# A change to a kernel

A Trainium2 kernel in raw Bass. Each change is traced through the code before it is run; then its result is given, and at the end why.

## The inputs

From the reference program:

~~~python
D_MODEL = 1024
BATCH = 1
SEQ = 1024
DEPTH = 1
PLE_DIM = 256
N_HEADS = 16
N_KV_HEADS = 2
HEAD_DIM = 64
GROUP = N_HEADS // N_KV_HEADS
ATTN_WIDTH = N_HEADS * HEAD_DIM
KV_WIDTH = N_KV_HEADS * HEAD_DIM
CONV_WIDTH = D_MODEL
CONV_KERNEL = 31
WINDOW = 128
BLOCK = 128
ROPE_DIM = HEAD_DIM // 4
ROPE_THETA = 500000.0
N_BRANCH = 2
EPS = 1e-6
MAX_POS_OFFSET = 1024
COL_SIZES = (CONV_WIDTH, CONV_WIDTH, CONV_WIDTH,
             ATTN_WIDTH, KV_WIDTH, KV_WIDTH, ATTN_WIDTH,
             D_MODEL, D_MODEL)
IN_WIDTH = sum(COL_SIZES)
kernel_name = "hybrid_conformer_conv_swa_sink_gated_merge"
_drawn_inputs = setup_inputs
def setup_inputs(seed: int = 0) -> dict:
    key = jax.random.key(seed)
    ks = jax.random.split(key, 20)
    f32 = jnp.float32
    x = jax.random.normal(ks[0], (BATCH, SEQ, D_MODEL), f32)
    p = jax.random.normal(ks[1], (DEPTH, BATCH, SEQ, PLE_DIM), f32)
    offsets = jax.random.randint(ks[2], (BATCH, 1), 0, MAX_POS_OFFSET, dtype=jnp.int32)
    positions = offsets + jnp.arange(SEQ, dtype=jnp.int32)[None, :]
    w_in = jax.random.normal(ks[3], (DEPTH, D_MODEL, IN_WIDTH), f32) * D_MODEL ** -0.5
    ln_pre = 1.0 + 0.05 * jax.random.normal(ks[4], (DEPTH, D_MODEL), f32)
    ln_post = 1.0 + 0.05 * jax.random.normal(ks[5], (DEPTH, D_MODEL), f32)
    w_dw = jax.random.normal(ks[6], (DEPTH, CONV_KERNEL, CONV_WIDTH), f32) * CONV_KERNEL ** -0.5
    b_dw = 0.02 * jax.random.normal(ks[7], (DEPTH, CONV_WIDTH), f32)
    conv_ln_g = 1.0 + 0.05 * jax.random.normal(ks[8], (DEPTH, CONV_WIDTH), f32)
    conv_ln_b = 0.02 * jax.random.normal(ks[9], (DEPTH, CONV_WIDTH), f32)
    w_pw = jax.random.normal(ks[10], (DEPTH, CONV_WIDTH, CONV_WIDTH), f32) * CONV_WIDTH ** -0.5
    sinks = 0.5 * jax.random.normal(ks[11], (DEPTH, N_HEADS), f32)
    w_br_conv = jax.random.normal(ks[12], (DEPTH, CONV_WIDTH, D_MODEL), f32) * CONV_WIDTH ** -0.5
    w_br_attn = jax.random.normal(ks[13], (DEPTH, ATTN_WIDTH, D_MODEL), f32) * ATTN_WIDTH ** -0.5
    w_out = jax.random.normal(ks[14], (DEPTH, D_MODEL, D_MODEL), f32) * D_MODEL ** -0.5
    w_ple_gate = jax.random.normal(ks[15], (DEPTH, D_MODEL, D_MODEL), f32) * D_MODEL ** -0.5
    w_ple_proj = jax.random.normal(ks[16], (DEPTH, PLE_DIM, D_MODEL), f32) * PLE_DIM ** -0.5
    return {"x": x, "p": p, "positions": positions, "w_in": w_in, "ln_pre": ln_pre,
            "ln_post": ln_post, "w_dw": w_dw, "b_dw": b_dw, "conv_ln_g": conv_ln_g,
            "conv_ln_b": conv_ln_b, "w_pw": w_pw, "sinks": sinks, "w_br_conv": w_br_conv,
            "w_br_attn": w_br_attn, "w_out": w_out, "w_ple_gate": w_ple_gate,
            "w_ple_proj": w_ple_proj}
def setup_inputs(seed=0):
    import zlib
    import numpy as np
    out = dict(_drawn_inputs(seed))
    spreads = {}
    factors = {'conv_ln_b': 4.323, 'sinks': 8.0}
    for name, (base, spread) in spreads.items():
        noise = np.random.default_rng([zlib.crc32(name.encode()), seed]).standard_normal(out[name].shape)
        drawn = base * np.exp(spread * noise) if base else spread * noise
        out[name] = __import__('jax').numpy.asarray(drawn.astype(out[name].dtype))
    for name, factor in factors.items():
        out[name] = (out[name] * factor).astype(out[name].dtype)
    return out
~~~

## The kernel

This version passes the check below. Parts that the changes do not touch are left out, as marked.

~~~python
from contextlib import ExitStack
import concourse.bass as bass
from concourse import mybir
F32 = mybir.dt.float32
F32R = mybir.dt.float32r
I32 = mybir.dt.int32
U32 = mybir.dt.uint32
ALU = mybir.AluOpType
ACT = mybir.ActivationFunctionType
AX_X = mybir.AxisListType.X
P = 128
D = 1024
S = 1024
KT = D // P
HALF = 512
# ... lines 16 to 18 left out
HEADS = 16
NB = S // P
HD = 64
EPS = 1e-6
SCALE = HD ** -0.5
NEG = -3.0e38
# ... lines 25 to 29 left out
C0 = 42
D0 = 50
# ... lines 32 to 38 left out
PLE_STEPS = 2
# ... lines 40 to 44 left out
def build(nc, dram):
    with ExitStack() as ctx:
        def sem(name):
            return ctx.enter_context(nc.semaphore(name))
        KB = 1024
        start = (nc.sbuf_base + 31) // 32 * 32
        RA, RB, RC, RD, RE = (start + 32 * KB * j for j in range(5))
        W = start + 160 * KB
        G = W + 24 * KB
        def at(name, shape, dt, offset):
            return nc.alloc_sbuf_tensor_at(name, [P] + shape, dt, offset=offset)
        h_hi = at("h_hi", [KT, S], F32R, RA)
        h_lo = at("h_lo", [KT, S], F32R, RB)
        ple_out = at("ple_out", [KT, S], F32, RB)
        conv = at("conv", [KT, S], F32, RC)
        qo = at("qo", [KT, S], F32, RD)
        p_raw = at("p_raw", [PLE_KT, S], F32, RD)
        p_hi = at("p_hi", [PLE_KT, S], F32R, RD + 8 * KB)
        p_lo = at("p_lo", [PLE_KT, S], F32R, RD + 16 * KB)
        u_size = (4 * (PAD + S) + 31) // 32 * 32
        u = [at(f"u{j}", [PAD + S], F32, RD + 32 * KB - u_size * (2 - j)) for j in range(2)]
        kdup = at("kdup", [2, S], F32, RE)
        vkeys = at("vkeys", [NB, P], F32, RE + 8 * KB)
        cos_t = at("cos_t", [S], F32, RE + 12 * KB)
        sin_t = at("sin_t", [S], F32, RE + 16 * KB)
# ... lines 70 to 80 stand in the diff
        c_hi = at("c_hi", [KT, S], F32R, RB)
        c_lo = at("c_lo", [KT, S], F32R, RC)
        y_hi = at("y_hi", [KT, S], F32R, RE)
        y_lo = at("y_lo", [KT, S], F32R, RD)
        m_hi = at("m_hi", [KT, S], F32R, RB)
        m_lo = at("m_lo", [KT, S], F32R, RA)
        wout = at("wout", [KT, S], F32, RC)
        x1_hi = at("x1_hi", [KT, S], F32R, RE)
# ... lines 89 to 91 left out
        w_hi = at("w_hi", [2, KT * P], F32R, W + 8 * KB)
        w_lo = at("w_lo", [2, KT * P], F32R, W + 16 * KB)
        tanh_t = at("tanh_t", [S], F32, G)
        diag = at("diag", [NB, P], F32, G)
        diag_ln = at("diag_ln", [NB, P], F32, G + 4 * KB)
        tanh_h = at("tanh_h", [HALF], F32, G + 2 * KB)
        ring_h = at("ring_h", [2, 2, HALF], F32, G + 4 * KB)
# ... lines 99 to 105 stand in the diff
        upper = at("upper", [P], F32, G + 21 * KB)
        upper_q = at("upper_q", [P], F32, G + 21 * KB + 512)
        cols = at("cols", [NCOL], F32, G + 22 * KB)
        small = G + 22 * KB + 4 * ((NCOL + 7) // 8 * 8)
        names = {}
        for name, n in (("half_g", KT), ("half_b", KT), ("mean_sq", 8), ("rstd", 8), ("expo", 8), ("sinks", 16),
                        ("smax", 16), ("nmax", 16), ("esink", 16), ("denom", 16), ("rden", 16)):
# ... lines 113 to 115 left out
        sinks, smax, nmax, esink, denom, rden = (names[n] for n in ("sinks", "smax", "nmax", "esink", "denom", "rden"))
        assert small <= nc.sbuf_usable_end
        psg = ctx.enter_context(nc.psum_tensor("psg", [P, 2, S], F32))
        psb = ctx.enter_context(nc.psum_tensor("psb", [P, 4, HALF], F32))
# ... lines 120 to 125 left out
        w_lo_ready = sem("w_lo_ready")
        tile_done = sem("tile_done")
        ps_free = [sem("ps_free0"), sem("ps_free1")]
        spilled = [sem("spilled0"), sem("spilled1")]
        ple_spilled = [sem(f"ple_spilled{k}") for k in range(KT)]
        gate_loaded = [sem("gate_loaded0"), sem("gate_loaded1")]
        tanh_ready = sem("tanh_ready")
# ... lines 133 to 149 left out
        bcast_done = sem("bcast_done")
        full_ready = sem("full_ready")
        hi_ready = sem("hi_ready")
        lo_ready = sem("lo_ready")
        conv_done = sem("conv_done")
# ... lines 155 to 162 stand in the diff
        rope_done = sem("rope_done")
        k_dup = sem("k_dup")
        v_turned = sem("v_turned")
        v_ready = sem("v_ready")
        scores_done = sem("scores_done")
        cur_copied = sem("cur_copied")
        prev_used = sem("prev_used")
        max_ready = sem("max_ready")
# ... lines 171 to 177 stand in the diff
        ln_tanh = sem("ln_tanh")
        ln_full = sem("ln_full")
        out_ready = sem("out_ready")
        stored = sem("stored")
        XT, PT, WALL, COLS, CONST, POS, SINKS, OUT = (dram[n] for n in (
# ... lines 183 to 190 stand in the diff
            def __init__(self, eng, s):
                self.eng, self.s, self.base, self.n = eng, s, 0, 0
            def step(self, ins):
                ins.then_inc(self.s, 1)
                self.n += 1
            def wait(self):
                self.eng.wait_ge(self.s, self.base + self.n)
            def enter(self, i, per, first=0):
                self.before, self.per = self.base + self.n, per
                self.base, self.n = (i - first) * per + self.before, 0
            def leave(self, times):
                assert self.n == self.per, (self.n, self.per)
                self.base, self.n = self.before + self.per * times, 0
# ... lines 204 to 209 left out
        def _(sp):
            def load_weights(step, slot, need=None):
                if need is not None:
                    sp.wait_ge(w_lo_ready, need)
                sp.dma_start(w_raw[:, slot, :], WALL[:, step, :]).then_inc(w_loaded[slot], 16)
# ... lines 215 to 222 left out
            sp.dma_start(ident[:], CONST[:, 0, :]).then_inc(consts_loaded, 16)
            sp.dma_start(cols[:], COLS).then_inc(consts_loaded, 16)
            sp.dma_start(upper[:], CONST[:, 1, :]).then_inc(consts_loaded, 16)
            sp.dma_start(upper_q[:], CONST[:, 2, :]).then_inc(consts_loaded, 16)
            sp.dma_start(sinks[:], SINKS).then_inc(consts_loaded, 16)
# ... lines 228 to 242 left out
        def _(pe):
            def product(slot, rhs_hi, rhs_lo, ready=None, kts=KT, wslot=0, wk=0, halves=(0, 1), beside=None):
                for k in range(kts):
# ... lines 246 to 250 left out
                    for n, (w, r) in enumerate(passes):
                        for h in halves:
                            mm = nc.tensor.matmul(psg[:, slot, h * HALF:(h + 1) * HALF],
# ... lines 254 to 257 left out
            def first_pair():
                order = [(0, 0)] + [(slot, k - slot) for k in range(1, KT - 2) for slot in range(2)]
                order += [(0, KT - 2), (0, KT - 1)] + [(1, k) for k in range(KT - 3, KT)]
                for slot, k in order:
# ... lines 262 to 266 left out
                    for n, (w, r) in enumerate(((w_hi, h_hi), (w_lo, h_hi), (w_hi, h_lo))):
                        for h in range(2):
                            mm = nc.tensor.matmul(psg[:, slot, h * HALF:(h + 1) * HALF], w[:, slot, k * P:(k + 1) * P],
# ... lines 270 to 273 left out
            def tile(a2, j, rhs_hi, rhs_lo, ready=None, halves=(0, 1), beside=None):
                pe.wait_ge(w_lo_ready, a2 * 2 + (j + PLE_STEPS + 1))
                pe.wait_ge(ps_free[j], a2 + 4)
                product(j, rhs_hi, rhs_lo, ready, wslot=j, halves=halves, beside=beside)
# ... lines 278 to 291 left out
            def mean_square(ready, count, blocks=range(NB)):
                pe.wait_ge(ready, count)
                for c in blocks:
                    mm = nc.tensor.matmul(psb[:, 2, c:c + 1], sums[:, c * P:(c + 1) * P], ones[:, 0:1],
                                          start=True, stop=True)
                mm.then_inc(msq_done, 1)
            def broadcast(n, banks=(0, 1), source=diag):
                pe.wait_ge(diag_ready, n)
                dg = source[:].rearrange("p c q -> p (c q)")
                for h, bank in enumerate(banks):
                    mm = nc.tensor.matmul(psb[:, bank, :], ones[:], dg[:, h * HALF:(h + 1) * HALF], start=True, stop=True)
                mm.then_inc(bcast_done, 1)
# ... lines 304 to 306 left out
            for t in range(KT):
                if t % 4 == 0:
                    pe.wait_ge(w_lo_ready, t // 4 + 1)
                if t >= 2:
                    pe.wait_ge(ps_free[t % 2], t // 2)
                product(t % 2, p_hi, p_lo, kts=PLE_KT, wslot=t // 4, wk=(t % 4) * PLE_KT,
                        beside=p_tile_ready if t == 0 else None)
# ... lines 314 to 318 left out
            pairs(A0 + 2, Q0, h_hi, h_lo)
            def turn_values(k):
                if k != 1:
                    return
                pe.wait_ge(ps_free[1], 4 + V_TILE // 2 + 1)
                for c in range(NB):
                    mm = nc.tensor.transpose(psb[:, 2 + c // 4, (c % 4) * P:(c % 4 + 1) * P], v_t[:, c * P:(c + 1) * P], ident[:])
                mm.then_inc(v_turned, 1)
# ... lines 327 to 416 stand in the diff
            tile(D0 // 2 + 3, 1, h_hi, h_lo, beside=lambda k: broadcast(2, source=diag_ln) if k == 1 else None)
            pairs(E0, F0, o_hi, o_lo, KT)
            pairs(F0, G0, c_hi, c_lo, 2 * KT)
            pairs(G0, H0, y_hi, y_lo, 3 * KT)
# ... lines 421 to 428 left out
        def _(pool):
            own = Chain(pool, pool_own)
            nc.gpsimd.memset(ones[:], 1.0).then_inc(init_done, 1)
            own.step(nc.gpsimd.memset(expo[:], -0.5))
            def rsqrt(n, c=slice(0, NB)):
                pool.wait_ge(msq_ready, n)
                own.wait()
# ... lines 436 to 440 left out
            own.wait()
            nc.gpsimd.tensor_scalar(cos_t[:], cos_t[:], -2.0, 1.0, ALU.mult, ALU.add).then_inc(trig_ready, 1)
            nc.gpsimd.tensor_scalar(sin_t[:], sin_t[:], cols[:, COL_SGN:COL_SGN + 1], None, ALU.mult).then_inc(trig_ready, 1)
# ... lines 444 to 449 left out
        def _(act):
            def settled():
                act.nop(nofuse=True)
            def high(a2, j):
                act.wait_ge(w_loaded[j % 2], (a2 + j // 2) * 16 + 32)
                act.wait_ge(tile_done, a2 * 2 + (j + KT - 1))
                nc.scalar.activation(w_hi[:, j % 2, :], w_raw[:, j % 2, :], ACT.Copy).then_inc(w_hi_ready, 1)
            def product_done(a2, j):
                act.wait_ge(tile_done, a2 * 2 + (j + KT + 1))
            def read_out(a2, j):
                act.wait_ge(ps_free[j], a2 + 5)
# ... lines 461 to 463 left out
            def spill(dst, slot):
                act.dma_start(dst, ring[:, slot, :]).then_inc(spilled[slot], 16)
# ... lines 466 to 518 left out
            def glu_and_merge(i, first=False):
# ... lines 520 to 522 left out
                nc.scalar.activation(tanh_t[:], psg[:, 0, :], ACT.Tanh, scale=0.5).then_inc(ps_free[0], 1)
# ... lines 524 to 526 left out
                if not first:
                    act.wait_ge(spilled[0], i * 16)
                nc.scalar.activation(ring[:, 0, :], psg[:, 0, :], ACT.Tanh, scale=0.5).then_inc(ps_free[0], 1)
                act.wait_ge(ps_free[0], i * 2 + 6)
# ... lines 531 to 533 left out
                if not first:
                    act.wait_ge(spilled[1], i * 16)
                nc.scalar.activation(ring[:, 1, :], psg[:, 1, :], ACT.Tanh, scale=0.5).then_inc(ps_free[1], 1)
                act.wait_ge(ps_free[1], i * 2 + 6)
# ... lines 538 to 542 left out
            nc.scalar.activation(v_t[:], cos_t[:], ACT.Sin, scale=0.5).then_inc(sin_ready, 1)
# ... lines 544 to 546 left out
            nc.scalar.activation(k_raw[:], psg[:, 0, :], ACT.Copy).then_inc(qk_raw, 1)
            high(K_TILE // 2, 2)
            product_done(K_TILE // 2, 1)
            act.wait_ge(trig_ready, 1)
            nc.scalar.activation(v_t[:], psg[:, 1, :], ACT.Copy).then_inc(ps_free[1], 1)
            def query_pair(i, conv_over=False):
                for j in range(2):
                    high(i + Q0 // 2, j + 1)
                    product_done(i + Q0 // 2, j)
                    if conv_over:
                        act.wait_ge(conv_done, KT + 1)
                    settled()
                    nc.scalar.activation(qo[:, i * 2 + j, :], psg[:, j, :], ACT.Copy).then_inc(qk_raw, 1)
            query_pair(0)
            act.wait_ge(rope_done, 1)
            for g in range(2):
                for half in range(2):
                    act.dma_start(kdup[half * HD:(half + 1) * HD, g, :], k_raw[g * HD:(g + 1) * HD, :]).then_inc(k_dup, 16)
            act.wait_ge(v_turned, 1)
            nc.scalar.activation(vkeys[:].rearrange("p c d -> p (c d)"), psb[:, 2:4, :].rearrange("p b s -> p (b s)"),
# ... lines 567 to 642 stand in the diff
                act.wait_ge(centred, c + 1)
                if c >= 2:
                    act.wait_ge(var_summed, c)
                nc.scalar.activation(ring[:, c % 2, :], conv[:, c, :], ACT.Square).then_inc(sq_made, 1)
            for m in range(KT):
                a2, j = (D0 + m) // 2, m % 2
                product_done(a2, j)
                act.wait_ge(full_ready, m + KT)
                nc.scalar.activation(tanh_t[:], psg[:, j, :], ACT.Tanh, scale=0.5).then_inc(tanh_ready, 1)
                high(a2, j + 2)
                act.wait_ge(full_ready, m + (KT + 1))
                split_high(o_hi, m, qo[:, m, :], 0.5)
# ... lines 655 to 657 left out
            def load_gate(r, slot, a2):
                act.wait_ge(ps_free[slot], a2 + 4)
                act.dma_start(ring[:, slot, :], GATES[:, r, :]).then_inc(gate_loaded[slot], 16)
            def norm_tanh(k):
# ... lines 662 to 664 left out
                nc.scalar.activation((tanh_t, work)[k % 2][:], conv[:, k, :], ACT.Tanh, bias=half_b[:, k:k + 1],
                                     scale=half_g[:, k:k + 1]).then_inc(ln_tanh, 1)
# ... lines 667 to 670 left out
            for m in range(KT):
                a2, j = (E0 + m) // 2, m % 2
                load_gate(m, j, a2)
                if m == 0:
                    act.wait_ge(tile_done, E0 + KT)
# ... lines 676 to 705 left out
            def w_out_tile(a2, j, m, h):
                half = slice(h * HALF, (h + 1) * HALF)
# ... lines 708 to 713 left out
            def x1_high(h, k):
                half = slice(h * HALF, (h + 1) * HALF)
# ... lines 716 to 719 left out
            def gate_tile(a2, j, m, h, more=True, again=True):
                half = slice(h * HALF, (h + 1) * HALF)
# ... lines 722 to 747 left out
        def _(dve):
            own = Chain(dve, vec)
            stt = nc.vector.scalar_tensor_tensor
            def product_done(a2, j):
                dve.wait_ge(tile_done, a2 * 2 + (j + KT + 1))
            def low(step, slot):
                dve.wait_ge(w_hi_ready, step + 1)
                nc.vector.tensor_tensor(w_lo[:, slot, :], w_raw[:, slot, :], w_hi[:, slot, :].bitcast(F32),
                                        ALU.subtract).then_inc(w_lo_ready, 1)
            def tile_low(t):
                low(t + PLE_STEPS, t % 2)
# ... lines 759 to 828 left out
            def conv_steps():
                for i in range(KT):
# ... lines 831 to 847 left out
                    own.wait()
                    nc.vector.tensor_tensor(acc, acc, work[:], ALU.add).then_inc(conv_done, 1)
# ... lines 850 to 861 left out
            def rope(t, slot, count, free):
                dve.wait_ge(qk_raw, count)
                dve.wait_ge(trig_ready, 2)
                dve.nop(nofuse=True)
                nc.vector.stream_shuffle(rtmp[:], psg[:, slot, :], swap).then_inc(ps_free[slot], 1)
                dve.wait_ge(ps_free[slot], free)
                own.step(nc.vector.tensor_tensor(rtmp[:], rtmp[:], sin_t[:], ALU.mult))
                own.step(nc.vector.tensor_tensor(t, t, cos_t[:], ALU.mult))
                own.wait()
                nc.vector.tensor_tensor(t, t, rtmp[:], ALU.add).then_inc(rope_done, 1)
            tile_low(Q0)
            taps(4)
            rope(k_raw[:], 0, 1, K_TILE // 2 + 5)
            for j in range(KT):
                tile_low(Q0 + 1 + j)
                taps(5 if j < 4 else 40)
                dve.wait_ge(rope_done, j + 1)
# ... lines 879 to 946 stand in the diff
            def add_to_variance(c):
                dve.wait_ge(sq_made, c + 1)
                dve.wait_ge(var_summed, c + 1)
                nc.vector.tensor_tensor(sums[:], sums[:], ring[:, c % 2, :], ALU.add).then_inc(var_summed, 1)
            own.wait()
            for m in range(KT):
# ... lines 953 to 959 stand in the diff
                nc.vector.tensor_tensor(qo[:, m, :], qo[:, m, :], work[:], ALU.mult).then_inc(full_ready, 1)
                if m < KT // 2:
                    centre(2 * m)
                    centre(2 * m + 1)
                split_low(o_lo, o_hi, m, qo[:, m, :], m + (KT + 1), 0.5)
# ... lines 965 to 969 left out
            def norm_scale(k):
                dve.wait_ge(bcast_done, 2)
                nc.vector.tensor_tensor(conv[:, k, :], conv[:, k, :], banks01, ALU.mult).then_inc(ln_scaled, 1)
            def norm_finish(k):
                dve.wait_ge(ln_tanh, k + 1)
                own.step(nc.vector.tensor_scalar(conv[:, k, :], conv[:, k, :], col("ln_g", k), col("ln_b", k), ALU.mult, ALU.add))
                own.wait()
                stt(conv[:, k, :], (tanh_t, work)[k % 2][:], 1.0, conv[:, k, :], ALU.add, ALU.mult).then_inc(ln_full, 1)
# ... lines 978 to 982 left out
            for m in range(KT):
# ... lines 984 to 994 left out
                stt(merged[:, m, :], ring[:, j, :], 1.0, psg[:, j, :], ALU.add, ALU.mult).then_inc(ps_free[j], 1)
                tile_low(E0 + m + 2)
            c_low(KT - 1)
            with dve.Fori(0, KT // 2) as i:
                for j in range(2):
# ... lines 1000 to 1002 left out
                    nc.vector.tensor_tensor(work[:], psg[:, j, :], ring[:, j, :], ALU.mult).then_inc(ps_free[j], 1)
# ... lines 1004 to 1017 left out
            def add_square(a2, j, m, h):
                half = slice(h * HALF, (h + 1) * HALF)
# ... lines 1020 to 1022 left out
            def x1_full(h, k):
                half = slice(h * HALF, (h + 1) * HALF)
# ... lines 1025 to 1029 left out
            def x1_low(h, k):
                half = slice(h * HALF, (h + 1) * HALF)
# ... lines 1032 to 1039 left out
            def gate_tile(a2, j, m, h):
                half = slice(h * HALF, (h + 1) * HALF)
# ... lines 1042 to 1074 left out
def kernel(x, p, positions, w_in, ln_pre, ln_post, w_dw, b_dw, conv_ln_g, conv_ln_b,
           w_pw, sinks, w_br_conv, w_br_attn, w_out, w_ple_gate, w_ple_proj):
# ... lines 1077 to 1084 left out
    first = np.stack([glu, val, gconv, gattn], axis=2).reshape(P, 4 * KT, KT * P)
    ple = k_major(np.asarray(w_ple_proj)[0]).reshape(P, PLE_STEPS, KT * P)
    weights = np.concatenate([ple, first, k, v, q, cgate, agate] +
                             [k_major(np.asarray(w)[0]) for w in (w_br_attn, w_pw, w_br_conv, w_out, w_ple_gate)], axis=1)
    per_tile = lambda a: np.asarray(a)[0].reshape(KT, P).T
    taps = np.asarray(w_dw)[0].reshape(TAPS, KT, P).transpose(2, 1, 0).reshape(P, KT * TAPS)
    dim = np.arange(P) % HD
    inv = np.where(dim < 16, (500000.0 ** (-(dim % 8) / 8.0)), 0.0).astype(np.float32)
    sgn = np.where(dim < 8, -1.0, 1.0).astype(np.float32)
    cols = np.concatenate([per_tile(a) for a in (ln_pre, ln_post, conv_ln_g, conv_ln_b, b_dw)] +
# ... lines 1095 to 1101 stand in the diff
        "weights": weights, "cols": cols, "masks": masks,
        "positions": np.broadcast_to(np.asarray(positions), (P, S)),
        "sinks_b": np.broadcast_to(np.asarray(sinks)[0][order], (P, HEADS)),
    }
    arrays = {n: np.ascontiguousarray(a) for n, a in arrays.items()}
# ... lines 1107 to 1115 left out
~~~

## The check

Each version is built for the chip and then run in the instruction-level simulator with its race detector on. The run must end, and the outputs must be finite and agree with the reference within bounds. A version can fail by a data race, a semaphore race, a deadlock, NaN or inf, wrong values, a read of memory that it has not written, or a refusal by the build. The simulator fills memory that was never written with NaN and refuses most reads of bytes that still belong to an earlier tile.

## Change 1, to the kernel above

~~~diff
--- before.py
+++ after.py
@@ -70,11 +70,10 @@
         rtmp = at("rtmp", [S], F32, RE + 20 * KB)
         v_t = at("v_t", [S], F32, RE + 24 * KB)
         k_raw = at("k_raw", [S], F32, RE + 28 * KB)
-        probs = at("probs", [HEADS, P], F32, RE + 12 * KB)
-        pt_cur = at("pt_cur", [2, HALF], F32, RE + 20 * KB)
-        pt_prev = at("pt_prev", [2, HALF], F32, RE + 24 * KB)
-        kblk = at("kblk", [2, 2 * P], F32, RE + 28 * KB)
-        vblk = at("vblk", [2, P], F32, RE + 30 * KB)
+        probs = [at(f"probs{g}", [HEADS // 2, P], F32, RE + KB * (24, 12)[g]) for g in range(2)]
+        pt_all = at("pt_all", [2, HALF], F32, RE + 16 * KB)
+        pt_prev = at("pt_prev", [2, HALF], F32, RE + 20 * KB)
+        vstep = at("vstep", [NB - 1, P], F32, RE + 28 * KB)
         o_hi = at("o_hi", [KT, S], F32R, RE)
         o_lo = at("o_lo", [KT, S], F32R, RD)
         merged = at("merged", [KT, S], F32, RA)
@@ -99,7 +98,6 @@
         ring = at("ring", [2, S], F32, G + 4 * KB)
         work = at("work", [S], F32, G + 12 * KB)
         square = at("square", [HALF], F32, G + 14 * KB)
-        q_blk = at("q_blk", [KT, P], F32, G + 12 * KB)
         sums = at("sums", [S], F32, G + 16 * KB)
         ident = at("ident", [P], F32, G + 20 * KB)
         ones = at("ones", [P], F32, G + 20 * KB + 512)
@@ -155,8 +153,9 @@
         csum_done = sem("csum_done")
         x_again = [sem("x_again0"), sem("x_again1")]
         ple_loaded = [sem("ple_loaded0"), sem("ple_loaded1")]
-        qk_ready = sem("qk_ready")
-        vb_ready = sem("vb_ready")
+        vstep_ready = sem("vstep_ready")
+        half_done = sem("half_done")
+        half_free = sem("half_free")
         mean_done = sem("mean_done")
         centred = sem("centred")
         qk_raw = sem("qk_raw")
@@ -171,7 +170,8 @@
         exp_done = sem("exp_done")
         probs_ready = sem("probs_ready")
         turned = sem("turned")
-        pt_ready = sem("pt_ready")
+        pt_masked = sem("pt_masked")
+        pt_copied = sem("pt_copied")
         pv_done = sem("pv_done")
         o_ready = sem("o_ready")
         ln_scaled = sem("ln_scaled")
@@ -183,8 +183,11 @@
             "xT", "pT", "weights", "cols", "masks", "positions", "sinks_b", "outT"))
         GATES, PLE = dram["gates"], dram["ple"]
         banks01 = psb[:, 0:2, :].rearrange("p b s -> p (b s)")
-        def score_banks(gp):
-            return psb[:, 2 * (gp % 2):2 * (gp % 2) + 2, :].rearrange("p b (h k) -> p (b h) k", h=2)
+        def score_banks(jp):
+            return psb[:, 2 * jp:2 * jp + 2, :].rearrange("p b (h k) -> p (b h) k", h=2)
+        turn_bank, out_bank = psg[:, 1, 0:HALF], psg[:, 1, HALF:S]
+        def four(g, jp):
+            return slice(8 * g + 4 * jp, 8 * g + 4 * jp + 4)
         def col(name, k):
             return cols[:, k + COL[name]:k + COL[name] + 1]
         class Chain:
@@ -327,90 +330,104 @@
             tile(Q0 // 2, 0, h_hi, h_lo)
             tile(Q0 // 2, 1, h_hi, h_lo, beside=turn_values)
             pairs(Q0 + 2, C0, h_hi, h_lo)
-            def block_stages(n, first=False):
-                def scores(g):
-                    if g == 0 or first:
-                        pe.wait_ge(qk_ready, n * 2 + (3 if g or not first else 2))
+            def scores(p, jp):
+                n, g = divmod(p, 2)
+                i = 2 * p + jp
+                if n == 0 and jp == 0:
+                    pe.wait_ge(rope_done, 5 + 4 * g)
+                    pe.wait_ge(k_dup, 64)
+                if i == 0:
+                    pe.wait_ge(v_ready, 1)
+                if i >= 2:
+                    pe.wait_ge(prev_used, i - 1)
+                for j2 in range(2):
                     for par in range(2):
-                        if g == 1:
-                            pe.wait_ge(prev_used, n * 4 + (par + 1))
-                        elif not first and par == 0:
-                            pe.wait_ge(pt_ready, n * 4)
-                        elif not first:
-                            pe.wait_ge(o_ready, n * 2)
-                        for j in range(4):
-                            rows = slice(par * HD, par * HD + HD)
-                            c = j % 2 * 2 * P
-                            rhs = kblk[rows, g, P:] if first else kblk[rows, g, :]
-                            mm = nc.tensor.matmul(psb[:, 2 * par + j // 2, c + (P if first else 0):c + 2 * P],
-                                                  q_blk[rows, 4 * g + j, :], rhs, start=True, stop=True)
-                            if j == 3:
-                                mm.then_inc(scores_done, 1)
-                def transposes(g):
-                    pe.wait_ge(probs_ready, n * 2 + (g + 1))
-                    if g == 0:
-                        pe.wait_ge(prev_used, n * 4 + 3)
-                    else:
-                        pe.wait_ge(pt_ready, n * 4 + 2)
-                    for gp in (2 * g, 2 * g + 1):
-                        for j in range(4):
-                            mm = nc.tensor.transpose(psb[:, gp % 2, j * P:(j + 1) * P], probs[:, 4 * gp + j, :], ident[:])
-                        mm.then_inc(turned, 1)
-                def outputs(g):
-                    pe.wait_ge(pt_ready, n * 4 + (2 * g + 2))
-                    if g == 0:
-                        pe.wait_ge(vb_ready, n + 1)
-                    pe.wait_ge(prev_used, n * 4 + 4)
-                    for part, pt in ((1, pt_cur), (0, pt_prev)):
-                        if first and part == 0:
-                            continue
-                        for par in range(2):
-                            mm = nc.tensor.matmul(psb[par * HD:(par + 1) * HD, 2 + g, :], vblk[:, part, g * HD:(g + 1) * HD],
-                                                  pt[:, par, :], start=(part == 1), stop=(part == 0 or first))
-                            if part == 0 or first:
-                                mm.then_inc(pv_done, 1)
-                return scores, transposes, outputs
-            def attention(n, slot, c2, second=False):
-                scores, _, _ = block_stages(n)
-                _, last_transposes, last_outputs = block_stages(n - 1, second)
-                def beside(k):
+                        rows = slice(par * HD, par * HD + HD)
+                        lo = P if n == 0 else 0
+                        mm = nc.tensor.matmul(psb[:, 2 * jp + par, j2 * 2 * P + lo:(j2 + 1) * 2 * P],
+                                              qo[rows, 4 * g + 2 * jp + j2, n * P:(n + 1) * P],
+                                              kdup[rows, g, n * P - P + lo:(n + 1) * P], start=True, stop=True)
+                mm.then_inc(scores_done, 1)
+            def turn(p, jp):
+                n, g = divmod(p, 2)
+                i = 2 * p + jp
+                pe.wait_ge(probs_ready, i + 1)
+                if i == 0:
+                    pe.wait_ge(ps_free[1], C0 // 2 + 4)
+                else:
+                    pe.wait_ge(pt_copied, i)
+                if i > 4:
+                    pe.wait_ge(pt_masked, i - 4)
+                for h in range(4):
+                    mm = nc.tensor.transpose(turn_bank[:, h * P:(h + 1) * P], probs[g][:, 4 * jp + h, :], ident[:])
+                mm.then_inc(turned, 1)
+            def outputs(p, jp):
+                n, g = divmod(p, 2)
+                i = 2 * p + jp
+                pe.wait_ge(pt_copied, i + 1)
+                if n > 0:
+                    pe.wait_ge(pt_masked, i - 3)
+                    pe.wait_ge(vstep_ready, 1)
+                if jp == 0 and p > 0:
+                    pe.wait_ge(o_ready, p)
+                gs = slice(g * HD, (g + 1) * HD)
+                for par in range(2):
+                    mm = nc.tensor.matmul(out_bank[par * HD:(par + 1) * HD, jp * 2 * P:(jp + 1) * 2 * P], vkeys[:, n, gs],
+                                          pt_all[:, i % 2, par * 2 * P:(par + 1) * 2 * P], start=True, stop=(n == 0))
+                    if n == 0:
+                        mm.then_inc(pv_done, 1)
+                for par in range(2 if n > 0 else 0):
+                    nc.tensor.matmul(out_bank[par * HD:(par + 1) * HD, jp * 2 * P:(jp + 1) * 2 * P], vstep[:, n - 1, gs],
+                                     pt_prev[:, i % 2, par * 2 * P:(par + 1) * 2 * P], start=False,
+                                     stop=True).then_inc(pv_done, 1)
+            def attention(p):
+                n, h = divmod(p, 2)
+                t = C0 + n
+                half = slice(h * HALF, (h + 1) * HALF)
+                scores(p, 0)
+                if h == 0:
+                    pe.wait_ge(w_lo_ready, t + PLE_STEPS + 1)
+                if n == 0:
+                    pe.wait_ge(ps_free[0], C0 // 2 + 4)
+                elif h == 0:
+                    pe.wait_ge(half_free, n)
+                else:
+                    pe.wait_ge(ps_free[(t - 1) % 2], (t - 1) // 2 + 5)
+                for k in range(KT):
                     if k == 2:
-                        last_transposes(0)
-                    elif k == 4:
-                        last_outputs(0)
-                        last_transposes(1)
-                    elif k == 6:
-                        last_outputs(1)
-                        scores(0)
-                        scores(1)
-                tile(c2, slot, h_hi, h_lo, beside=beside)
-            scores, _, _ = block_stages(0, True)
-            pe.wait_ge(v_ready, 1)
-            scores(0)
-            tile(C0 // 2, 0, h_hi, h_lo, beside=lambda k: scores(1) if k == 6 else None)
-            attention(1, 1, C0 // 2, True)
-            with pe.Fori(1, NB // 2) as i:
-                attention(i * 2, 0, i + C0 // 2)
-                attention(i * 2 + 1, 1, i + C0 // 2)
-            _, last_transposes, last_outputs = block_stages(NB - 1)
+                        if p > 0:
+                            turn(p - 1, 0)
+                        scores(p, 1)
+                    elif k == 4 and p > 0:
+                        outputs(p - 1, 0)
+                        turn(p - 1, 1)
+                    elif k == 6 and p > 0:
+                        outputs(p - 1, 1)
+                    for m, (w, r) in enumerate(((w_hi, h_hi), (w_lo, h_hi), (w_hi, h_lo))):
+                        mm = nc.tensor.matmul(psg[:, 0, half], w[:, t % 2, k * P:(k + 1) * P], r[:, k, half],
+                                              start=(k == 0 and m == 0), stop=(k == KT - 1 and m == 2))
+                mm.then_inc((half_done, tile_done)[h], 1)
+            for p in range(2 * NB):
+                attention(p)
             def attention_end(k):
-                if k == 2:
-                    last_transposes(0)
+                if k == 1:
+                    turn(2 * NB - 1, 0)
+                elif k == 2:
+                    outputs(2 * NB - 1, 0)
+                    turn(2 * NB - 1, 1)
                 elif k == 4:
-                    last_outputs(0)
-                    last_transposes(1)
-                elif k == 6:
-                    last_outputs(1)
+                    outputs(2 * NB - 1, 1)
             def conv_mean(k):
                 if k != 1:
                     return
                 pe.wait_ge(csum_done, KT + 1)
-                pe.wait_ge(pt_ready, 4 * NB)
-                pe.wait_ge(o_ready, 2 * NB)
                 for h in range(2):
                     mm = nc.tensor.matmul(psb[:, h, :], ones[:], sums[:, h * HALF:(h + 1) * HALF], start=True, stop=True)
                 mm.then_inc(mean_done, 1)
+            pe.wait_ge(half_free, NB)
+            pe.wait_ge(ps_free[1], D0 // 2 + 4)
             tile(D0 // 2, 0, h_hi, h_lo, beside=attention_end)
+            pe.wait_ge(o_ready, 2 * NB)
             tile(D0 // 2, 1, h_hi, h_lo, beside=conv_mean)
             pairs(D0 + 2, D0 + 6, h_hi, h_lo)
             tile(D0 // 2 + 3, 0, h_hi, h_lo, beside=lambda k: mean_square(var_summed, KT + 1) if k == 1 else None)
@@ -567,76 +584,70 @@
                                  ACT.Copy).then_inc(v_ready, 1)
             query_pair(1)
             query_pair(2, True)
-            act.wait_ge(rope_done, 1 + KT // 2)
-            act.wait_ge(k_dup, 64)
-            nc.scalar.activation(q_blk[:, 0:KT // 2, :], qo[:, 0:KT // 2, 0:P], ACT.Copy).then_inc(qk_ready, 1)
-            nc.scalar.activation(kblk[:, :, P:], kdup[:, :, 0:P], ACT.Copy).then_inc(qk_ready, 1)
             query_pair(KT // 2 - 1)
-            act.wait_ge(rope_done, 1 + KT)
-            nc.scalar.activation(q_blk[:, KT // 2:, :], qo[:, KT // 2:, 0:P], ACT.Copy).then_inc(qk_ready, 1)
-            def load_qk(n):
-                settled()
-                nc.scalar.activation(q_blk[:], qo[:, :, bass.ds(n * P, P)], ACT.Copy).then_inc(qk_ready, 1)
-                settled()
-                nc.scalar.activation(kblk[:], kdup[:, :, bass.ds(n * P - P, 2 * P)], ACT.Copy).then_inc(qk_ready, 1)
-            def load_v(n, first=False):
-                if first:
-                    nc.scalar.activation(vblk[:, 1, :], vkeys[:, 0, :], ACT.Copy).then_inc(vb_ready, 1)
+            def copy_scores(p, jp):
+                n, g = divmod(p, 2)
+                i = 2 * p + jp
+                act.wait_ge(scores_done, i + 1)
+                if n > 0:
+                    act.wait_ge(turned, i - 3)
+                nc.scalar.activation(probs[g][:, 4 * jp:4 * jp + 4, :], score_banks(jp)[:, :, P:], ACT.Copy).then_inc(cur_copied, 1)
+            def copy_turned(p, jp):
+                i = 2 * p + jp
+                act.wait_ge(turned, i + 1)
+                if i >= 2:
+                    act.wait_ge(pv_done, 2 * (i - 1))
+                nc.scalar.activation(pt_all[:, i % 2, :], turn_bank, ACT.Copy).then_inc(pt_copied, 1)
+            def exps(p):
+                g = p % 2
+                act.wait_ge(max_ready, p + 1)
+                for h in range(8):
+                    head = slice(8 * g + h, 8 * g + h + 1)
+                    nc.scalar.activation(probs[g][:, h, :], probs[g][:, h, :], ACT.Exp, bias=nmax[:, head], scale=SCALE,
+                                         accum_out=denom[:, head])
+                g8 = slice(8 * g, 8 * g + 8)
+                nc.scalar.activation(esink[:, g8], esink[:, g8], ACT.Exp).then_inc(exp_done, 1)
+            def copy_outputs(p):
+                n, g = divmod(p, 2)
+                act.wait_ge(pv_done, 4 * (p + 1))
+                nc.scalar.activation(qo[:, 4 * g:4 * g + 4, n * P:(n + 1) * P],
+                                     out_bank.rearrange("p (m q) -> p m q", m=4), ACT.Copy).then_inc(o_ready, 1)
+            def gate_half(p):
+                n, h = divmod(p, 2)
+                half = slice(h * HALF, (h + 1) * HALF)
+                if h == 0:
+                    act.wait_ge(half_done, n + 1)
+                    if n > 0:
+                        act.wait_ge(half_free, n)
                 else:
-                    settled()
-                    nc.scalar.activation(vblk[:], vkeys[:, bass.ds(n - 1, 2), :], ACT.Copy).then_inc(vb_ready, 1)
-            act.wait_ge(v_ready, 1)
-            load_v(0, True)
-            def attention(n, first, last, c2, slot):
-                def copy_scores(gp):
-                    act.wait_ge(scores_done, n * 4 + (gp + 1))
-                    nc.scalar.activation(probs[:, 4 * gp:4 * gp + 4, :], score_banks(gp)[:, :, P:], ACT.Copy).then_inc(cur_copied, 1)
-                def exps(gp):
-                    for h in range(4 * gp, 4 * gp + 4):
-                        nc.scalar.activation(probs[:, h, :], probs[:, h, :], ACT.Exp, bias=nmax[:, h:h + 1], scale=SCALE,
-                                             accum_out=denom[:, h:h + 1])
-                    if gp % 2 == 1:
-                        g8 = slice(4 * gp - 4, 4 * gp + 4)
-                        nc.scalar.activation(esink[:, g8], esink[:, g8], ACT.Exp).then_inc(exp_done, 1)
-                def outputs(g):
-                    act.wait_ge(pv_done, n * 4 + (2 * g + 2))
-                    settled()
-                    nc.scalar.activation(qo[:, 4 * g:4 * g + 4, bass.ds(n * P, P)],
-                                         psb[:, 2 + g, :].rearrange("p (m q) -> p m q", m=4), ACT.Copy).then_inc(o_ready, 1)
-                if not first:
-                    act.wait_ge(turned, n * 4)
-                copy_scores(0)
-                copy_scores(1)
-                copy_scores(2)
-                act.wait_ge(max_ready, n * 2 + 1)
-                exps(0)
-                copy_scores(3)
-                exps(1)
-                act.wait_ge(max_ready, n * 2 + 2)
-                exps(2)
-                exps(3)
-                product_done(c2, slot)
-                if not first:
-                    act.wait_ge(ps_free[1 - slot], c2 + 4 + slot)
-                nc.scalar.activation(tanh_t[:], psg[:, slot, :], ACT.Tanh, scale=0.5).then_inc(tanh_ready, 1)
-                high(c2, slot + 2)
-                if not last:
-                    load_qk(n + 1)
-                outputs(0)
-                outputs(1)
-                if not last:
-                    load_v(n + 1)
-                read_out(c2, slot)
-                spill(GATES[:, n + KT, :], slot)
-            c2 = C0 // 2
-            high(c2, 1)
-            attention(0, True, False, c2, 0)
-            attention(1, False, False, c2, 1)
-            with act.Fori(1, NB // 2 - 1) as i:
-                attention(i * 2, False, False, i + c2, 0)
-                attention(i * 2 + 1, False, False, i + c2, 1)
-            attention(NB - 2, False, False, c2 + NB // 2 - 1, 0)
-            attention(NB - 1, False, True, c2 + NB // 2 - 1, 1)
+                    product_done((C0 + n) // 2, n % 2)
+                    if n > 0:
+                        act.wait_ge(ps_free[(n - 1) % 2], (C0 + n - 1) // 2 + 5)
+                nc.scalar.activation(tanh_t[:, half], psg[:, 0, half], ACT.Tanh, scale=0.5).then_inc(tanh_ready, 1)
+                if h == 1:
+                    high((C0 + n) // 2, n % 2 + 2)
+            def spill_gate(n):
+                read_out((C0 + n) // 2, n % 2)
+                spill(GATES[:, n + KT, :], n % 2)
+            high(C0 // 2, 1)
+            for p in range(2 * NB):
+                copy_scores(p, 0)
+                if p > 0:
+                    gate_half(p - 1)
+                    copy_turned(p - 1, 0)
+                copy_scores(p, 1)
+                if p > 0:
+                    copy_turned(p - 1, 1)
+                exps(p)
+                if p > 0:
+                    copy_outputs(p - 1)
+                if p > 0 and p % 2 == 0:
+                    spill_gate(p // 2 - 1)
+            gate_half(2 * NB - 1)
+            copy_turned(2 * NB - 1, 0)
+            copy_turned(2 * NB - 1, 1)
+            copy_outputs(2 * NB - 1)
+            spill_gate(NB - 1)
             act.wait_ge(spilled[0], 16 * 12)
             act.wait_ge(spilled[1], 16 * 12)
             def square_conv(c):
@@ -879,68 +890,78 @@
                 rope(qo[:, j, :], j % 2, j + 2, (Q0 + j) // 2 + 5)
             def heads(ap, n):
                 return ap.rearrange("p (a q) -> p a q", a=1).to_broadcast([P, n, P])
-            def attention(n, first, c2, slot):
-                def maxima(gp):
-                    hs = slice(4 * gp, 4 * gp + 4)
-                    dve.wait_ge(cur_copied, n * 4 + (gp + 1))
-                    if first:
-                        stt(probs[:, hs, :], heads(upper_q[:], 4), NEG, probs[:, hs, :], ALU.mult, ALU.add).then_inc(prev_used, 1)
-                    else:
-                        dve.nop(nofuse=True)
-                        nc.vector.copy_predicated(probs[:, hs, :], heads(upper_q[:].bitcast(U32), 4),
-                                                  score_banks(gp)[:, :, 0:P]).then_inc(prev_used, 1)
-                    dve.wait_ge(prev_used, n * 4 + (gp + 1))
-                    own.step(nc.vector.tensor_reduce(smax[:, hs], probs[:, hs, :], AX_X, ALU.max))
-                    if gp % 2 == 1:
-                        g8 = slice(8 * (gp // 2), 8 * (gp // 2) + 8)
-                        own.wait()
-                        own.step(stt(smax[:, g8], smax[:, g8], SCALE, sinks[:, g8], ALU.mult, ALU.max))
-                        own.wait()
-                        own.step(nc.vector.tensor_scalar(nmax[:, g8], smax[:, g8], -1.0, None, ALU.mult))
-                        own.wait()
-                        nc.vector.tensor_tensor(esink[:, g8], sinks[:, g8], smax[:, g8], ALU.subtract).then_inc(max_ready, 1)
-                def normalise(g):
-                    g8 = slice(8 * g, 8 * g + 8)
-                    dve.wait_ge(exp_done, n * 2 + (g + 1))
-                    own.step(nc.vector.tensor_tensor(denom[:, g8], denom[:, g8], esink[:, g8], ALU.add))
-                    own.wait()
-                    own.step(nc.vector.reciprocal(rden[:, g8], denom[:, g8]))
-                    own.wait()
-                    nc.vector.tensor_tensor(probs[:, g8, :], probs[:, g8, :],
-                                            rden[:, g8].rearrange("p (h a) -> p h a", a=1).to_broadcast([P, 8, P]),
+            def maxima(p, jp):
+                n, g = divmod(p, 2)
+                i = 2 * p + jp
+                hs = four(g, jp)
+                four_probs = probs[g][:, 4 * jp:4 * jp + 4, :]
+                dve.wait_ge(cur_copied, i + 1)
+                if n == 0:
+                    stt(four_probs, heads(upper_q[:], 4), NEG, four_probs, ALU.mult, ALU.add).then_inc(prev_used, 1)
+                else:
+                    nc.vector.copy_predicated(four_probs, heads(upper_q[:].bitcast(U32), 4),
+                                              score_banks(jp)[:, :, 0:P]).then_inc(prev_used, 1)
+                dve.wait_ge(prev_used, i + 1)
+                own.step(nc.vector.tensor_reduce(smax[:, hs], four_probs, AX_X, ALU.max))
+            def with_sinks(p):
+                g8 = slice(8 * (p % 2), 8 * (p % 2) + 8)
+                own.wait()
+                own.step(stt(smax[:, g8], smax[:, g8], SCALE, sinks[:, g8], ALU.mult, ALU.max))
+                own.wait()
+                own.step(nc.vector.tensor_scalar(nmax[:, g8], smax[:, g8], -1.0, None, ALU.mult))
+                own.wait()
+                nc.vector.tensor_tensor(esink[:, g8], sinks[:, g8], smax[:, g8], ALU.subtract).then_inc(max_ready, 1)
+            def normalise(p):
+                g = p % 2
+                g8 = slice(8 * g, 8 * g + 8)
+                dve.wait_ge(exp_done, p + 1)
+                own.step(nc.vector.tensor_tensor(denom[:, g8], denom[:, g8], esink[:, g8], ALU.add))
+                own.wait()
+                own.step(nc.vector.reciprocal(rden[:, g8], denom[:, g8]))
+                own.wait()
+                for jp in range(2):
+                    hs = four(g, jp)
+                    four_probs = probs[g][:, 4 * jp:4 * jp + 4, :]
+                    nc.vector.tensor_tensor(four_probs, four_probs,
+                                            rden[:, hs].rearrange("p (h a) -> p h a", a=1).to_broadcast([P, 4, P]),
                                             ALU.mult).then_inc(probs_ready, 1)
-                def split_window(g):
-                    for gp in (2 * g, 2 * g + 1):
-                        dve.wait_ge(turned, n * 4 + (gp + 1))
-                        if g == 1 or not first:
-                            dve.wait_ge(pv_done, n * 4 + 2 * g)
-                        ps = psb[:, gp % 2, :].rearrange("p (j q) -> p j q", j=4)
-                        prev = pt_prev[:, gp % 2, :].rearrange("p (j q) -> p j q", j=4)
-                        cur = pt_cur[:, gp % 2, :].rearrange("p (j q) -> p j q", j=4)
-                        own.step(nc.vector.tensor_tensor(prev, ps, heads(upper[:], 4), ALU.mult))
-                        own.wait()
-                        nc.vector.tensor_tensor(cur, ps, prev, ALU.subtract).then_inc(pt_ready, 1)
-                maxima(0)
-                maxima(1)
-                maxima(2)
-                maxima(3)
-                normalise(0)
-                split_window(0)
-                normalise(1)
-                dve.wait_ge(tanh_ready, n + 1)
-                dve.wait_ge(spilled[slot], (c2 - C0 // 2) * 16 + 16 * 8)
-                stt(ring[:, slot, :], tanh_t[:], 1.0, psg[:, slot, :], ALU.add, ALU.mult).then_inc(ps_free[slot], 1)
-                low(c2 * 2 + (slot + 2 + PLE_STEPS), slot)
-                split_window(1)
-            c2 = C0 // 2
+            def mask_turned(p, jp):
+                i = 2 * p + jp
+                if p < 2:
+                    return
+                dve.wait_ge(turned, i + 1)
+                dve.wait_ge(pv_done, 2 * (i - 1))
+                nc.vector.tensor_tensor(pt_prev[:, i % 2, :].rearrange("p (h q) -> p h q", h=4),
+                                        turn_bank.rearrange("p (h q) -> p h q", h=4), heads(upper[:], 4),
+                                        ALU.mult).then_inc(pt_masked, 1)
+            def gate_half(p):
+                n, h = divmod(p, 2)
+                half = slice(h * HALF, (h + 1) * HALF)
+                dve.wait_ge(tanh_ready, p + 1)
+                dve.wait_ge(spilled[n % 2], (n // 2) * 16 + 16 * 8)
+                stt(ring[:, n % 2, half], tanh_t[:, half], 1.0, psg[:, 0, half], ALU.add, ALU.mult).then_inc(
+                    (half_free, ps_free[n % 2])[h], 1)
+                if h == 1:
+                    tile_low(C0 + n + 2)
             tile_low(C0 + 1)
-            attention(0, True, c2, 0)
-            attention(1, False, c2, 1)
-            with dve.Fori(1, NB // 2) as i:
-                own.enter(i, 2 * 16, 1)
-                attention(i * 2, False, i + c2, 0)
-                attention(i * 2 + 1, False, i + c2, 1)
-            own.leave(NB // 2 - 1)
+            dve.wait_ge(v_ready, 1)
+            dve.wait_ge(k_dup, 64)
+            nc.vector.tensor_tensor(vstep[:], vkeys[:, 0:NB - 1, :], vkeys[:, 1:NB, :], ALU.subtract).then_inc(vstep_ready, 1)
+            for p in range(2 * NB):
+                if p > 0:
+                    normalise(p - 1)
+                maxima(p, 0)
+                if p > 0:
+                    mask_turned(p - 1, 0)
+                maxima(p, 1)
+                with_sinks(p)
+                if p > 0:
+                    mask_turned(p - 1, 1)
+                    gate_half(p - 1)
+            normalise(2 * NB - 1)
+            mask_turned(2 * NB - 1, 0)
+            mask_turned(2 * NB - 1, 1)
+            gate_half(2 * NB - 1)
             def centre(c):
                 dve.wait_ge(mean_done, 1)
                 stt(conv[:, c, :], banks01, -1.0 / D, conv[:, c, :], ALU.mult, ALU.add).then_inc(centred, 1)
@@ -953,7 +974,7 @@
                 a2, j = (D0 + m) // 2, m % 2
                 if m == 6:
                     variance(2)
-                dve.wait_ge(tanh_ready, m + (KT + 1))
+                dve.wait_ge(tanh_ready, m + (2 * KT + 1))
                 stt(work[:], tanh_t[:], 1.0, psg[:, j, :], ALU.add, ALU.mult).then_inc(ps_free[j], 1)
                 tile_low(D0 + m + 2)
                 dve.wait_ge(ps_free[j], a2 + 5)
@@ -1095,7 +1116,7 @@
                           [taps, inv[:, None], sgn[:, None]], axis=1)
     part, free = np.arange(P)[:, None], np.arange(P)[None, :]
     masks = np.stack([part == free, part > free, free > part], axis=1).astype(np.float32)
-    order = [2 * (4 * g + j) + par for g in range(2) for par in range(2) for j in range(4)]
+    order = [2 * (4 * g + 2 * jp + j2) + par for g in range(2) for jp in range(2) for par in range(2) for j2 in range(2)]
     arrays = {
         "xT": np.asarray(x)[0].T.reshape(KT, P, S).transpose(1, 0, 2),
         "pT": np.asarray(p)[0, 0].T.reshape(PLE_KT, P, S).transpose(1, 0, 2),
~~~

### Trace

1. Hunks in order.
- Buffers: `probs` becomes two 4 KB tiles at RE+24K (g=0) and RE+12K (g=1). `pt_all` is RE+16..20K, `pt_prev` RE+20..24K, `vstep` (7·128·4 = 3.5 KB) RE+28..31.5K.
- `q_blk`, `kblk`, `vblk` go.
- Semaphores: `vstep_ready`, `half_done`, `half_free`, `pt_masked`, `pt_copied` are added; `qk_ready`, `vb_ready`, `pt_ready` go.
- Banks: scores use psb 2jp, 2jp+1; turning uses psg slot 1 half 0; outputs use psg slot 1 half 1; gate products use psg slot 0 by halves.
- PE, ACT and DVE attention loops are unrolled over p = 0..15. The `tanh_ready` offset becomes 2·KT+1, and the host `order` of heads changes.

2. Old tenants of the region. cos_t is RE+12..16K, sin_t 16..20K, rtmp 20..24K, v_t 24..28K, k_raw 28..32K. probs[0] lies on v_t. Its first write is ACT `copy_scores(0,0)` after `scores_done` 1. v_t is read by `turn_values`, which increments `v_turned`, and ACT waited on `v_turned` 1 before writing vkeys. Closed.

3. probs[1] lies on cos_t, whose last reader is the rope of q7. `copy_scores(1,0)` waits `scores_done` 3. PE `scores(1,0)` has p=1, n=0, g=1, jp=0 and waits `rope_done` 5+4 = 9. Rope counts are k=1 and q=8, so 9 in all: every rope is complete, including its reads of cos_t and sin_t. pt_all over sin_t is written after `turned` 1, which PE raises in attention(1) after that wait. pt_prev over rtmp is DVE's own; its first write, for p=2, follows `turned` 5, hence rope 9. The order closes through PE.

4. vstep lies on k_raw. DVE waits `k_dup` 64, the four kdup DMAs that read k_raw, and `v_ready` 1. Rope of k_raw is DVE's own, and `rope_done` 1 was waited before. It writes vkeys[n]−vkeys[n+1] for n=0..6. Closed.

5. Score inputs: rope for g=0 covers k and q0..q3, count 5. `scores(0,*)` waits `rope_done` 5 and `k_dup` 64. Is kdup read with n=0 in bounds? lo=P gives columns 0..128. For n=1 columns run 0..256. Good. psb banks 2,3 were read by the vkeys copy; `v_ready` 1 is waited at i=0 and scores(0,1) comes later on the same queue. The banks 0,1 of psb earlier held norm broadcasts, whose readers precede rope on DVE. The layout is psb[2jp+par, j2·256], so `score_banks` index = par·2+j2, matching the new `order` (g, jp, par, j2) with head 2(4g+2jp+j2)+par.

6. Reuse of score banks. `scores(p,jp)` waits `prev_used` i−1 = 2(p−1)+jp+1, i.e. the same jp of p−1. Does `prev_used` also cover ACT's copy? maxima waits `cur_copied` i+1 first, so yes. Does ACT copying and DVE copy_predicated of one bank collide? DVE follows `cur_copied`. And scores(p,0) runs beside ACT on banks 2,3 only. Closed.

7. psg slot 0. attention(0) waits `ps_free[0]` C0/2+4 = 25. Each ps_free[0] count per pair is one, and at tile C0/2 the old `tile` waited a2+4 = 25. Half 0 for n≥1 waits `half_free` n (DVE stt of half 0 for n−1). Half 1 waits `ps_free[(t−1)%2]` (t−1)//2+5: for n=1, ps_free[0] ≥ 26, incremented by gate_half(1). For n=2, ps_free[1] ≥ 26. Counts alternate correctly. Is half 1 for n=0 free? The first wait covers it all.

8. turn_bank/out_bank. turn i=0 waits `ps_free[1]` 25, freeing slot 1 of the q7 rope. Is that raised by the shuffle, whereas ACT's qo copy precedes it through `qk_raw`? Yes. Now ps_free[1] also counts gate n odd, from 26, fine. Turn i waits `pt_copied` i and, for i>4, `pt_masked` i−4. Masks count from i=4: mask i makes pt_masked i−3, so turn i needs mask i−1, which is i−4. Correct.

9. Do ACT `copy_turned` and DVE `mask_turned` both read turn_bank after `turned` i+1, with nothing between them? copy_turned waits `turned` i+1 and `pv_done` 2(i−1). mask_turned waits `turned` i+1 and `pv_done` 2(i−1). Neither waits on the other's semaphore for index i. turn_bank is one whole bank, psg[:,1,0:512], all 128 partitions. The Trainium skill's PSUM page states that any two different engines on one bank × quadrant raise PSUM_COLLISION, with ScalarE read against VectorE read included. That is an unordered pair if no other chain separates them.

10. Chain search at p=2, i=4. ACT order in iteration p=3: copy_scores(3,0), gate_half(2), copy_turned(2,0), copy_scores(3,1). DVE: normalise(2), maxima(3,0), mask_turned(2,0), maxima(3,1). maxima(3,0) waits `cur_copied` 7, raised by copy_scores(3,0), before copy_turned. DVE then has no wait on `pt_copied`. In the other direction ACT's gate_half(2) waits half_done 2 and half_free 1, both old; copy_turned has no `pt_masked` wait. So the two reads are unordered and both are released by the same `turned` 5.

11. Does the same hold for jp=1? copy_turned(2,1) follows copy_scores(3,1); mask_turned(2,1) follows maxima(3,1) and with_sinks, where maxima waits `cur_copied` 8. turned 6 frees both. Again no edge. Whether the checker counts two reads as a bank conflict is the open point: a plain data race needs a write, but the Trainium skill calls read against read a hardware error. In the earlier version DVE alone read the turned bank (both multiplication and subtraction), so this pairing is new.

12. Other pairings on bank granularity. out_bank is separate from turn_bank: 512 fp32 each is a full bank. psg slot 0 half 0 is read by ACT tanh, then by DVE after `tanh_ready`. In score banks, ACT before DVE. tanh_t half 0 reuse for p+2: ACT waits `half_free` n; half 1 waits ps_free of n−1. Good.

13. Outputs. `pt_all` slot i%2 rewrite waits `pv_done` 2(i−1): each i gives two increments, so outputs through i−2 are done. With n=0 the par loop increments twice; with n>0 the second loop does. The result is vkeys[n]·all + (vkeys[n−1]−vkeys[n])·prev, as needed. Start flags: jp=1's `start=True` clears the bank's bits, but jp=0's group is finished and its data stay; par quadrants are apart. `outputs(p,0)` waits `o_ready` p. For the mask it waits `pt_masked` i−3 (n>0). Good.

14. Deadlock check, p=1. PE: scores(1,0) needs prev_used 1; then half 1 of tile 0; turn(0,0) needs probs_ready 1, from normalise(0) after exp_done 1; scores(1,1); outputs(0,0) needs pt_copied 1. ACT gate_half(0) needs half_done 1, already given; copy_scores(1,0) given. DVE maxima(1,0) given. No cycle. The last: attention_end turns p=15 in tile D0/2, slot 0, waiting `half_free` 8 and `ps_free[1]` D0/2+4 = 29; counts 25+4 = 29 with gate 7 done. gate_half(15) on DVE comes after mask_turned(15,*), which needs turned 31, which PE issues only inside tile D0/2, after waiting `ps_free[1]` 29. Is that a cycle?

15. gate_half(15) handles n=7, h=1, and increments ps_free[7%2] = ps_free[1] to C0/2+4+4 = 29. DVE's order is normalise(15), mask_turned(15,0), mask_turned(15,1), gate_half(15). mask_turned(15,0) waits `turned` 31 (i=30). PE's turn(15,0) comes only from attention_end, after `pe.wait_ge(ps_free[1], D0 // 2 + 4)`. D0=50 gives 29. Start value: turn(0,0) requires C0//2+4 = 25 before any gate tile, and half-1 waits require 25+1 for n=1; n=1,3,5,7 raise 26,27,28,29. So 29 needs gate n=7.

16. The count must be tested against the base. For n=7 (t=49) read_out waits ps_free[1] ≥ 24+5 = 29, consistent with gate n=7 giving 29. If the base could exceed 25, earlier waits would be loose; rope q7 passes `free` = (Q0+7)//2+5 and Q0+8 = C0, so (41)//2+5 = 25 is the value after the q7 shuffle. Base 25 is exact. So PE waits for 29, DVE holds it behind turned 31, and PE owes turned 31 after the wait. ACT's gate_half(15) comes before copy_turned(15,0), but `ps_free[1]` 29 is raised by DVE's gate_half(15), so it does not help.

17. Ranking: the closed cycle between PE and DVE is certain on every schedule at the end of attention. The read-read bank pairing is met earlier, from i=4, but has no write, and its outcome depends on how the checker treats reads. The forecast is a deadlock: PE at `ps_free[1]` 29, DVE at `turned` 31, with a bank conflict as the runner-up.

Verdict before the run: it deadlocks (chance of passing: 4 in 100).

### Result

The version failed with a data race.

~~~text
PsumBankConflict: PSUM bank conflict (core 0): DVE READ(psg) and the earlier Activation READ(psg) both use PSUM bank 2, partitions 0-31, and nothing orders them: the earlier instruction is Activation instruction #183 and engine DVE is only synchronized with Activation instructions through #181.
Prior Instruction I-3363 : ACT Activation wait:S[pv_done]>=6 out=[dt.float32@pt_all_68_set:[[1024, 128], [1, 512]]] in=[dt.float32@psg_set+1024:[[2048, 128], [1, 512]], 0, 1, 0] func=ActivationFunctionType.Copy  update:S[pt_copied]++1
Current Instruction I-5284 : DVE TensorTensor wait:S[pv_done]>=6 out=[dt.float32@pt_prev_69_set:[[1024, 128], [1, 512]]] in=[dt.float32@psg_set+1024:[[2048, 128], [1, 512]], dt.float32@upper_98_set:[[128, 128], [0, 4], [1, 128]]] op=AluOpType.mult  update:S[pt_masked]++1
~~~

## Trying a fix

Step 10 found it: `pv_done` >= 6 is 2(i-1) at i=4, so I-3363 is `copy_turned(2,0)` and I-5284 `mask_turned(2,0)`. The mask must wait for `pt_copied`. Steps 14 to 16 also hold: the last `gate_half` must precede the last masks.

~~~diff
--- before.py
+++ after.py
@@ -931,4 +931,5 @@
                     return
                 dve.wait_ge(turned, i + 1)
+                dve.wait_ge(pt_copied, i + 1)
                 dve.wait_ge(pv_done, 2 * (i - 1))
                 nc.vector.tensor_tensor(pt_prev[:, i % 2, :].rearrange("p (h q) -> p h q", h=4),
@@ -960,7 +961,7 @@
                     gate_half(p - 1)
             normalise(2 * NB - 1)
+            gate_half(2 * NB - 1)
             mask_turned(2 * NB - 1, 0)
             mask_turned(2 * NB - 1, 1)
-            gate_half(2 * NB - 1)
             def centre(c):
                 dve.wait_ge(mean_done, 1)
~~~

Each mask now reads the turn bank after the copy of the same index, and the copy waits on nothing the mask gives. At the end `gate_half(15)` needs only `tanh_ready` 16, which ACT raises before its last copies, so `ps_free[1]` reaches 29 and PE can issue turn 30. No count changes. The remaining risk is a fault behind both, in left-out lines or in the new value arithmetic; a pass is likely. Chance of passing: 85 in 100.

The patched version passed the check.

The run confirms that the race is gone and that the check ends; the patched version was not run on a chip. The added wait cures the fault and gives up the overlap of the two reads; by the printed code a wait in `copy_turned` for `pt_masked` i-3, from i = 4 on, would order the pair too, but that was not run. Neither hunk was tested alone. "needs only `tanh_ready` 16" is false: `gate_half(15)` also waits `spilled[1]` 176, and its `tile_low` waits `w_hi_ready` 54.

## Why change 1 failed

By the Trainium skill's PSUM page, two engines may not touch one bank and 32-partition quadrant at once, reads against reads included. A shared release orders neither reader after the other. Before the change `split_window` made both reads of the turned bank on DVE, one engine, so this pairing of two engines did not exist. A run on a chip would be harmed if the two reads overlap: the page measured `PSUM_COLLISION` and wrong read data for this pairing.

The trace in hindsight. Steps 9 to 11 found the pair, the index and the missing edge. Step 17 went wrong in the ranking: it set the pair aside because it "has no write" and put the later deadlock first as "certain on every schedule".

The rule that step 9 cited already decided the pair. The check's list does not name a PSUM bank conflict, but the result reports this one as a data race. The pair is reached at i = 4, while the cycle lies at the end of attention, behind `turned` 31.

The cycle of steps 14 to 16 stands in the failing code, but the run stopped before it. The patched version lacks it, because its second hunk issues the last gate half before the last masks. The first hunk alone would have kept it: `mask_turned(15, 0)` would still wait for `turned` 31 ahead of that gate half.

To carry over. When a change lets a second engine read a PSUM bank in a quadrant that another engine also reads, look for an order between the two readers, by a wait or a chain of waits, as well as between writer and reader; a shared producer semaphore releases both at once. Rank two unordered or cyclic faults by which is reached first.
